# A change to a kernel

A Trainium2 kernel in Tile for eight cores. Each change is traced through the code before it is run; then its result is given, and at the end why.

## The inputs

From the reference program:

~~~python
D_MODEL = 1024
BATCH = 1
SEQ = 512
DEPTH = 1
DEC_BATCH = 1
DEC_SEQ = 512
PAST_LEN = 128
GRID_W = 64
HA = 4
DK_A = 128
DV_A = 128
CONV_K = 5
CHUNK = 64
HB = 8
DH_B = 64
WIN_ROWS = 8
WIN_COLS = 16
N_EXPERTS = 16
EC_FACTOR = 2
D_EXPERT = 2048
RMS_EPS = 1e-6
N_MOD = 6
A_QKV_W = HA * DK_A * 2 + HA * DV_A
A_Z_W = HA * DV_A
A_W = HA * DV_A
B_W = HB * DH_B
IN_WIDTHS = (A_QKV_W, A_Z_W, 2 * HA, 2 * HA, B_W, B_W, B_W, D_MODEL, D_MODEL)
IN_WIDTH = sum(IN_WIDTHS)
kernel_name = "hybrid_deltanet_natten_ec_moe_encoder"
_drawn_inputs = setup_float32
def setup_float32(seed: int = 0) -> dict:
    key = jax.random.key(0)
    ks = jax.random.split(key, 24)
    nrm = lambda k, shp, s: jax.random.normal(k, shp, jnp.float32) * s
    dt = jnp.exp(jax.random.uniform(ks[10], (DEPTH, 2, HA), jnp.float32,
                                    minval=float(np.log(1e-3)), maxval=float(np.log(1e-1))))
    return {
        "x_prompt": nrm(ks[0], (BATCH, SEQ, D_MODEL), 1.0),
        "x_sample": nrm(ks[1], (DEC_BATCH, DEC_SEQ, D_MODEL), 1.0),
        "c_prompt": nrm(ks[2], (BATCH, D_MODEL), 1.0),
        "c_sample": nrm(ks[3], (DEC_BATCH, D_MODEL), 1.0),
        "w_ada": nrm(ks[4], (DEPTH, D_MODEL, N_MOD * D_MODEL), D_MODEL ** -0.5),
        "b_ada": nrm(ks[5], (DEPTH, N_MOD * D_MODEL), 0.02),
        "norm1_g": 1.0 + nrm(ks[6], (DEPTH, D_MODEL), 0.02),
        "w_in": nrm(ks[7], (DEPTH, D_MODEL, IN_WIDTH), D_MODEL ** -0.5),
        "conv_w": nrm(ks[8], (DEPTH, CONV_K, A_QKV_W), CONV_K ** -0.5),
        "a_log": jnp.log(jax.random.uniform(ks[9], (DEPTH, 2, HA), jnp.float32, minval=1.0, maxval=16.0)),
        "dt_bias": dt + jnp.log(-jnp.expm1(-dt)),
        "gn_w": 1.0 + nrm(ks[11], (DEPTH, DV_A), 0.02),
        "rpb": nrm(ks[12], (DEPTH, HB, 2 * WIN_ROWS - 1, 2 * WIN_COLS - 1), 0.02),
        "w_oa": nrm(ks[13], (DEPTH, A_W, D_MODEL), A_W ** -0.5),
        "w_ob": nrm(ks[14], (DEPTH, B_W, D_MODEL), B_W ** -0.5),
        "w_out": nrm(ks[15], (DEPTH, D_MODEL, D_MODEL), D_MODEL ** -0.5),
        "norm2_g": 1.0 + nrm(ks[16], (DEPTH, D_MODEL), 0.02),
        "w_router": nrm(ks[17], (DEPTH, D_MODEL, N_EXPERTS), D_MODEL ** -0.5),
        "w_gate": nrm(ks[18], (DEPTH, N_EXPERTS, D_MODEL, D_EXPERT), D_MODEL ** -0.5),
        "w_up": nrm(ks[19], (DEPTH, N_EXPERTS, D_MODEL, D_EXPERT), D_MODEL ** -0.5),
        "w_down": nrm(ks[20], (DEPTH, N_EXPERTS, D_EXPERT, D_MODEL), D_EXPERT ** -0.5),
        "final_g": 1.0 + nrm(ks[21], (D_MODEL,), 0.02),
    }
def setup_float32(seed=0):
    import zlib
    import numpy as np
    out = dict(_drawn_inputs(seed))
    spreads = {}
    factors = {'norm1_g': 3.298, 'gn_w': 4.468, 'rpb': 7.283, 'norm2_g': 2.814, 'final_g': 2.756}
    for name, (base, spread) in spreads.items():
        noise = np.random.default_rng([zlib.crc32(name.encode()), seed]).standard_normal(out[name].shape)
        drawn = base * np.exp(spread * noise) if base else spread * noise
        out[name] = __import__('jax').numpy.asarray(drawn.astype(out[name].dtype))
    for name, factor in factors.items():
        out[name] = (out[name] * factor).astype(out[name].dtype)
    return out
def setup_inputs():
    return {k: jnp.asarray(v).astype(jnp.bfloat16) for k, v in setup_float32(0).items()}
~~~

## The kernel

This version passes the check below. Parts that the changes do not touch are left out, as marked.

~~~python
import numpy as np
import concourse.bass as bass
from concourse import mybir
F32 = mybir.dt.float32
BF = mybir.dt.bfloat16
F16 = mybir.dt.float16
AF = mybir.ActivationFunctionType
ALU = mybir.AluOpType
AX = mybir.AxisListType.X
RG = [list(range(8))]
EPS = 1e-6
NEG = -1.0e30
def input_shard_spec():
    e8 = ("core_a", "core_b", "hbm")
    h4 = ("core_b", "hbm")
    return {
        "w_ada": (None, None, e8),
        "b_ada": (None, e8),
        "a_log": (None, None, h4),
        "dt_bias": (None, None, h4),
        "rpb": (None, h4, None, None),
        "w_gate": (None, e8, None, None),
# ... lines 23 to 25 left out
def _consts():
# ... lines 27 to 44 left out
    iot = np.tile(i[None, :].astype(np.float64), (n, 1))
# ... lines 46 to 54 left out
    for p in range(8):
# ... lines 56 to 59 left out
        for el in range(2):
            percore[p, 2 * p + el, 8 + el * 128: 8 + (el + 1) * 128] = 1.0
    return c16, clv, c32, percore
def kernel(tc, ins, outs):
    nc = tc.nc
    V, S, T, G, SY = nc.vector, nc.scalar, nc.tensor, nc.gpsimd, nc.sync
# ... lines 66 to 75 left out
    P = es.enter_context(tc.tile_pool(name="P", bufs=1))
    PS = es.enter_context(tc.tile_pool(name="PS", bufs=1, space=bass.MemoryType.PSUM))
    W = es.enter_context(tc.tile_pool(name="W", bufs=1))
    def mm(out, lhsT, rhs, start=True, stop=True, **kw):
        return T.matmul(out, lhsT, rhs, start=start, stop=stop, **kw)
    FR = mybir.dt.float32r
    cnt = [0]
    def ps(shape, tag="mm"):
        cnt[0] += 1
        return PS.tile(shape, F32, name=f"ps{cnt[0]}", tag=tag, bufs={"mm": 4, "nt": 2, "oacc": 1, "sm": 1}[tag])
    def wt(tag="w", dtype=BF, shape=(128, 4096)):
        cnt[0] += 1
        return W.tile(list(shape), dtype, name=f"w{cnt[0]}", tag=tag, bufs=7 if tag == "w" else 1)
    def r4(ap):
        return ap.rearrange("p (t f) -> p t f", t=4)
    def b4(ap):
        return ap.unsqueeze(1).to_broadcast([128, 4, 128])
    def warm(n, tag, dep):
        w_ = ps([128, 512], tag=tag)
        for i in range(n):
            m_ = mm(w_[:], C16[:, 0:128], C16[:, 0:512])
            if i == 0:
                after(m_, dep)
    def after(inst, dep):
        tc.add_manual_dep(inst.ins, dep.ins.name, mybir.DependencyInfo(mybir.DependencyClass.Sync, mybir.DependencyReason.DATA), reason="order")
    def preload(name, dep):
        i_ = S.preload_act_table_set(name)
        after(i_, dep)
        return i_
    PC = P.tile([128, 264], F32, name="PC")
    C16 = P.tile([128, c16n.shape[1]], F16, name="C16")
    C32 = P.tile([128, c32n.shape[1]], F32, name="C32")
    vecA = P.tile([64, 128], BF, name="vecA")
    V.memset(vecA[:], 0.0)
    vecB = P.tile([64, 128], BF, name="vecB")
# ... lines 111 to 117 left out
    def rows(eng, dst, r, nme):
        src = ins[nme]
        n = src.shape[1] // 128
        eng.dma_start(out=dst[r:r + n, :], in_=src[0].rearrange("(k p) -> k p", p=128))
    rows(SY, vecA, 0, "c_prompt")
    rows(S, vecA, 8, "c_sample")
    S.dma_start(out=C16[:], in_=c16d[:])
    for half in range(2):
# ... lines 126 to 130 left out
    for half in range(2):
# ... lines 132 to 138 left out
    BASES = (0, 512, 1024, 1536, 2064, 2576, 3088)
    wA = wt()
    win = {bi: wA[:, bi * 1024:(bi + 1) * 1024].rearrange("p (k n) -> p k n", k=8) for bi in range(4)}
    def loadwin(bi):
        SY.dma_start(out=win[bi], in_=w_in[:, :, bass.ds(BASES[bi] + hd * 128, 128)])
# ... lines 144 to 147 left out
    IOT = C16[:, 384:512]
# ... lines 149 to 152 left out
    NM = C32[:, 512:576]
    SA, SB, S64 = PC[:, 0:1], PC[:, 1:2], PC[:, 2:3]
    epst = P.tile([128, 4], F32, name="epst")
# ... lines 156 to 159 left out
    MH = P.tile([128, 4], F32, name="MH")
    V.memset(MH[:], -0.5)
    EB, ONEB, LQB, EB4 = epst[:, 0:1], epst[:, 1:2], epst[:, 2:3], epst[:, 3:4]
    def rsqrt(out, in_, scale, tmp, bias2=None, eps=None):
        S.activation(tmp, in_, AF.Ln, bias=EB if eps is None else eps, scale=scale)
        if bias2 is None:
            S.activation(out, tmp, AF.Exp, scale=-0.5)
        else:
            S.activation(out, tmp, AF.Exp, scale=-0.5, bias=bias2)
    Mc = tc.tile_pool(name="M", bufs=1)
    M = Mc.__enter__()
    rpbt = M.tile([15, 2, 31], BF, name="rpbt")
    G.dma_start(out=rpbt[:], in_=ins["rpb"][0].rearrange("h a b -> a h b"))
    adt = M.tile([128, 4], BF, name="adt")
    G.dma_start(out=adt[:, 0:2], in_=ins["a_log"][0].rearrange("d o -> o d").to_broadcast([128, 2]))
    G.dma_start(out=adt[:, 2:4], in_=ins["dt_bias"][0].rearrange("d o -> o d").to_broadcast([128, 2]))
    LVt = M.tile([128, 1792], F16, name="LVt")
    LV = [LVt[:, 0:896].rearrange("p (l f) -> p l f", l=7), LVt[:, 896:1792].rearrange("p (l f) -> p l f", l=7)]
    Ec = tc.tile_pool(name="E", bufs=1)
    E = Ec.__enter__()
    ib = E.tile([128, 3, 128], BF, name="ib")
    V.tensor_copy(out=ib[:, 2, :], in_=I16)
    pv = ps([128, 64])
    mm(pv[:], vecA[:], ib[0:64, 2, 0:64])
    vT = M.tile([128, 64], F32, name="vT")
    V.tensor_copy(out=vT[:], in_=pv[:])
    ba_b = vT[:, 16:22]
    ec = E.tile([128, 16], F32, name="ec")
    S.activation(ec[:], vT[:, 0:16], AF.Tanh, scale=0.5)
    V.scalar_tensor_tensor(out=ec[:], in0=ec[:], scalar=1.0, in1=vT[:, 0:16], op0=ALU.add, op1=ALU.mult)
    sct = E.tile([128, 2, 16], F16, name="sct")
    V.tensor_copy(out=sct[:, 0, :], in_=ec[:])
    V.tensor_tensor(out=sct[:, 1, :], in0=ec[:], in1=sct[:, 0, :], op=ALU.subtract)
    sc4 = sct[:].rearrange("p e (q k) -> p e q k", q=2)
    pa = ps([128, 6, 2, 2], tag="sm")
    for j in range(6):
        for k in range(8):
            mm(pa[:, j, :, :], adaw[k // 4][:, k % 4, j * 128:(j + 1) * 128], sc4[:, :, :, k], start=k == 0, stop=k == 7)
    mown = P.tile([128, 6, 2], F32, name="mown")
    mhi = E.tile([128, 6, 2], F32, name="mhi")
    V.tensor_copy(out=mhi[:], in_=pa[:, :, 1, :])
    V.tensor_tensor(out=mhi[:], in0=pa[:, :, 0, :], in1=mhi[:], op=ALU.add)
    V.scalar_tensor_tensor(out=mown[:], in0=mhi[:], scalar=0.5, in1=ba_b.unsqueeze(2).to_broadcast([128, 6, 2]), op0=ALU.mult, op1=ALU.add)
    mall = P.tile([128, 8, 12], F32, name="mall")
    def allgather(dst, src, pat="R p f -> S p R f", kind="repeat"):
        with tc.collective(replica_groups=RG, shared_outs=[dst], sems=1) as cc:
            (recv,) = cc.sems
            inc = cc.remote_dma_broadcast_einops(dst, src, remote_sem=recv, **{kind: pat})
            cc.wait_inc(recv, inc, acquire=[dst])
    allgather(mall[:], mown[:].rearrange("p a b -> p (a b)"))
    def gate(dst, src):
        V.tensor_copy(out=dst, in_=src)
    V.tensor_scalar(out=ib[:, 0, :], in0=I16, scalar1=SA, scalar2=None, op0=ALU.mult)
    V.tensor_scalar(out=ib[:, 1, :], in0=I16, scalar1=SB, scalar2=None, op0=ALU.mult)
    ss = E.tile([128, 8], F32, name="ss")
    junk = E.tile([128, 1024], BF, name="junk", bufs=2)
    t32 = E.tile([128, 8, 512], F32, name="t32")
    rs4 = E.tile([128, 8], F32, name="rs4")
    rt4 = E.tile([128, 4], F32, name="rt4")
    rrow = E.tile([128, 512], F32, name="rrow")
    prs = ps([128, 512], tag="oacc")
    for half in range(2):
        for t in (2 * half, 2 * half + 1):
            S.activation(junk[:], xt[0][:, t, :], AF.Square, accum_out=ss[:, t:t + 1])
            junkv = E.tile([128, 1024], BF, name="junkv", bufs=2)
# ... lines 225 to 227 left out
        V.tensor_scalar(out=rs4[:, hs], in0=ss[:, hs], scalar1=SA, scalar2=None, op0=ALU.mult)
        V.scalar_tensor_tensor(out=rs4[:, hs], in0=ss[:, 4 + 2 * half:6 + 2 * half], scalar=SB, in1=rs4[:, hs], op0=ALU.mult, op1=ALU.add)
        V.tensor_scalar(out=rt4[:, hs], in0=rs4[:, hs], scalar1=1.0 / 1024, scalar2=EPS, op0=ALU.mult, op1=ALU.add)
        G.tensor_tensor(out=rs4[:, 4 + 2 * half:6 + 2 * half], in0=rt4[:, hs], in1=MH[:, 0:2], op=ALU.pow)
        for t in (2 * half, 2 * half + 1):
            prm = mm(prs[:, t * 128:(t + 1) * 128], rs4[:, 4 + t:5 + t].to_broadcast([128, 128]), I32)
        if half == 0:
            prm0 = prm
        V.tensor_copy(out=rrow[:, half * 256:(half + 1) * 256], in_=prs[:, half * 256:(half + 1) * 256])
    pvb_ = ps([128, 64], tag="sm")
    mm(pvb_[:], vecB[:], ib[0:64, 2, 0:64])
    vB = M.tile([128, 64], F32, name="vB")
    V.tensor_copy(out=vB[:], in_=pvb_[:])
    g1, g2, gnw, cw = vB[:, 0:8], vB[:, 8:16], vB[:, 16:17], vB[:, 17:32]
    mods = mall[:].rearrange("p r (j q) -> p (r j) q", q=2)
    ms = P.tile([128, 48], F32, name="ms")
    V.tensor_scalar(out=ms[:], in0=mods[:, :, 0], scalar1=SA, scalar2=None, op0=ALU.mult)
    V.scalar_tensor_tensor(out=ms[:], in0=mods[:, :, 1], scalar=SB, in1=ms[:], op0=ALU.mult, op1=ALU.add)
    A1 = P.tile([128, 8], F32, name="A1")
    V.scalar_tensor_tensor(out=A1[:], in0=ms[:, 8:16], scalar=1.0, in1=g1, op0=ALU.add, op1=ALU.mult)
    xps = []
    for k in range(8):
        pt = ps([128, 512], tag="mm" if k < 4 or k > 5 else "nt")
# ... lines 251 to 253 left out
        xps.append(pt)
    warm(12, "sm", prm0)
    gate(wA[0:1, 1024:1025], mown[0:1, 0, 0:1])
    for bi in (1, 2, 3):
# ... lines 258 to 261 left out
    wvb = M.tile([128, 8, 144], BF, name="wvb")
# ... lines 263 to 267 left out
    wr = P.tile([128, 8, 16], BF, name="wr")
    SY.dma_start(out=wr[:], in_=ins["w_router"][0].rearrange("(k p) n -> p k n", p=128))
    xot = W.tile([128, 4096], BF, name="xot", tag="l0")
    xown = xot[:, 2048:4096].bitcast(F32)
    for q, nme in enumerate(("x_prompt", "x_sample")):
        SY.dma_start(out=xot[:, q * 1024:(q + 1) * 1024], in_=ins[nme][0, bass.ds(hd * 128, 128), :])
    sgtt = W.tile([128, 2048], F32, name="sgt", tag="l1")
    sgt = sgtt[:].rearrange("p (g f) -> p g f", g=16)
    exrt = W.tile([128, 2048], F32, name="exr", tag="l2")
    exrA = exrt[:, 0:1024].rearrange("p (r f) -> p r f", r=8)
    exrBt = P.tile([128, 1024], F32, name="exrB")
    exrs = [exrA, exrBt[:].rearrange("p (r f) -> p r f", r=8)]
    A2 = P.tile([128, 8, 2], F32, name="A2")
    A2o = P.tile([128, 8], F32, name="A2o")
    HP = [hT[:].rearrange("p (k f) -> p k f", k=8), hL[:].rearrange("p (k f) -> p k f", k=8)]
    for k in range(8):
        lastmod = V.scalar_tensor_tensor(out=t32[:, k, :], in0=xps[k][:], scalar=A1[:, k:k + 1], in1=rrow[:], op0=ALU.mult, op1=ALU.mult)
        S.activation(HP[0][:, k, :], t32[:, k, :], AF.Identity, bias=ms[:, k:k + 1])
        if k % 2:
            V.scalar_tensor_tensor(out=HP[1][:, k, :], in0=t32[:, k, :], scalar=ms[:, k:k + 1], in1=HP[0][:, k, :], op0=ALU.add, op1=ALU.subtract)
        else:
            S.activation(t32[:, k, :], t32[:, k, :], AF.Identity, bias=ms[:, k:k + 1])
            G.tensor_tensor(out=HP[1][:, k, :], in0=t32[:, k, :], in1=HP[0][:, k, :], op=ALU.subtract)
    NEGM = []
    for d in range(2):
        t_ = M.tile([128, 128], F32, name=f"ng{d}")
        V.tensor_scalar(out=t_[:], in0=U32[d], scalar1=1.0, scalar2=-NEG, op0=ALU.subtract, op1=ALU.mult)
        NEGM.append(t_)
    U16 = [U16f]
    U16b = M.tile([128, 128], F16, name="U16b")
    V.tensor_copy(out=U16b[:], in_=U32[1])
    U16.append(U16b[:])
    IN16 = M.tile([128, 128], F16, name="IN16")
    V.tensor_scalar(out=IN16[:], in0=I16, scalar1=-1.0, scalar2=None, op0=ALU.mult)
    ONEr = M.tile([128, 128], FR, name="ONEr")
    V.tensor_copy(out=ONEr[:], in_=ONE32)
    NOD = M.tile([128, 128], F32, name="NOD")
    V.tensor_scalar(out=NOD[:], in0=I32, scalar1=-1.0, scalar2=1.0, op0=ALU.mult, op1=ALU.add)
    gnh = M.tile([128, 1], F32, name="gnh")
    after(V.tensor_scalar(out=gnh[:], in0=gnw, scalar1=0.5, scalar2=None, op0=ALU.mult), lastmod)
    vTg2 = P.tile([128, 8], F32, name="vTg2")
    after(V.tensor_copy(out=vTg2[:], in_=g2), lastmod)
    dtb = M.tile([128, 2], F32, name="dtb")
    after(V.tensor_copy(out=dtb[:], in_=adt[:, 2:4]), lastmod)
    nea = M.tile([128, 2], F32, name="nea")
    after(S.activation(nea[:], adt[:, 0:2], AF.Exp), lastmod)
    rpT = E.tile([62, 15], BF, name="rpT")
    pr = ps([62, 15], tag="sm")
    mm(pr[:], rpbt[:].rearrange("a h b -> a (h b)"), ib[0:15, 2, 0:15])
    after(V.tensor_copy(out=rpT[:], in_=pr[:]), lastmod)
    TB = M.tile([128, 15, 64], BF, name="TB")
    for half in range(2):
        ptb = ps([128, 32, 15], tag="nt")
        for c in range(32):
            cc_ = half * 32 + c
            for hh in range(2):
                mm(ptb[hh * 64:(hh + 1) * 64, c, :], J2[:, hh, 63 - cc_:127 - cc_], rpT[:])
        tbi = V.tensor_tensor(out=TB[:, :, half * 32:(half + 1) * 32], in0=ptb[:].rearrange("p c d -> p d c"),
                        in1=NM[:, half * 32:(half + 1) * 32].unsqueeze(1).to_broadcast([128, 15, 32]), op=ALU.add)
        after(tbi, lastmod)
    wgt = []
    for j in range(4):
# ... lines 330 to 347 left out
    def chunk(gsrc=None):
        c = len(ch)
        tg = order[c]
        t_ = W2.tile([128, 4096], BF, name=f"v{c}", tag="v", bufs=6) if tg == "v" else wt(tg)
        el, j = c // 12, c % 12
        if j < 8:
            v_ = t_[:].rearrange("p (k n) -> p k n", k=8)
            src = (wg_src if j % 2 == 0 else wu_src)[el][:, :, (j // 2) * 512:(j // 2 + 1) * 512]
        else:
            v_ = t_[:].rearrange("p (k n) -> p k n", k=4)
            src = wd_src[el][:, (j - 8) * 4:(j - 7) * 4, :]
        if gsrc is not None:
            G.tensor_copy(out=t_[0:1, 0:1], in_=gsrc)
        SY.dma_start(out=v_, in_=src)
        ch.append(v_)
    for _ in range(2):
        chunk()
    hown = M.tile([128, 2, 8, 128], F16, name="hown")
    Ec.__exit__(None, None, None)
    Dc = tc.tile_pool(name="D", bufs=1)
    D = Dc.__enter__()
    def dt(name, shape=(128, 512), dtype=F32, tag=None, bufs=1):
        cnt[0] += 1
        return D.tile(list(shape), dtype, name=f"{name}_{cnt[0]}", tag=tag or name, bufs=bufs)
    def proj(bi, tag="mm"):
        p_ = ps([128, 512], tag=tag)
        for k in range(8):
            for e in range(2):
                mm(p_[:], win[bi][:, k, :], HP[e][:, k, :], start=k == 0 and e == 0, stop=k == 7 and e == 1)
        return p_
    tanhs = []
    def conv(bi, p_):
        a = dt("pc", bufs=2)
        V.tensor_scalar(out=a[:], in0=p_[:], scalar1=cw[:, bi * 5 + 2:bi * 5 + 3], scalar2=None, op0=ALU.mult)
        for s_ in (-2, -1, 1, 2):
            lo, hi = max(0, -s_), 512 - max(0, s_)
            V.scalar_tensor_tensor(out=a[:, lo:hi], in0=p_[:, lo + s_:hi + s_], scalar=cw[:, bi * 5 + 2 + s_:bi * 5 + 3 + s_],
                                   in1=a[:, lo:hi], op0=ALU.mult, op1=ALU.add)
        th = dt("th", bufs=2)
        tanhs.append(S.activation(th[:], a[:], AF.Tanh, scale=0.5))
        y = dt(f"y{bi}")
        V.scalar_tensor_tensor(out=y[:], in0=th[:], scalar=1.0, in1=a[:], op0=ALU.add, op1=ALU.mult)
        return y
    qbd = dt("qbd", (128, 2, 8, 128), F16)
    G.memset(qbd[:], 0.0)
# ... lines 393 to 411 left out
    V.scalar_tensor_tensor(out=zs[:], in0=thz[:], scalar=1.0, in1=pz[:], op0=ALU.add, op1=ALU.mult)
# ... lines 413 to 416 left out
        V.tensor_copy(out=ba16[:, :, 2 * j:2 * j + 2].rearrange("p c t -> p t c"), in_=pvbs[j][:, :, 128:144])
# ... lines 418 to 420 left out
        V.tensor_copy(out=bt[:, d, :], in_=ba16[:, bass.ds(hd + 4 * d, 1), :].rearrange("p o t -> p (o t)"))
        V.tensor_scalar(out=al[:, d, :], in0=ba16[:, bass.ds(hd + 8 + 4 * d, 1), :].rearrange("p o t -> p (o t)"),
                        scalar1=dtb[:, d:d + 1], scalar2=None, op0=ALU.add)
    beta = dt("beta", (128, 2, 4))
    tb_ = S.activation(beta[:], bt[:], AF.Tanh, scale=0.5)
    V.tensor_scalar(out=beta[:], in0=beta[:], scalar1=0.5, scalar2=0.5, op0=ALU.mult, op1=ALU.add)
    pl6 = preload("natural_log_exp_and_others", tb_)
    for i_ in tanhs:
        after(pl6, i_)
    def natten():
        pq = proj(4, "nt")
        q32 = dt("pe", bufs=2)
        V.tensor_scalar(out=q32[:], in0=pq[:], scalar1=0.125, scalar2=None, op0=ALU.mult)
        for hh in range(2):
            hs = slice(hh * 64, (hh + 1) * 64)
            qv = q32[hs, :].rearrange("p (i c) -> p i c", i=8)
            S.copy(out=qbd[hs, 0, :, hs], in_=qv)
            V.tensor_tensor(out=qbd[hs, 1, :, hs], in0=qv, in1=qbd[hs, 0, :, hs], op=ALU.subtract)
        yield
        pk_ = proj(5, "nt")
        kb = dt("kb", (128, 2, 512), F16)
        S.copy(out=kb[:, 0, :], in_=pk_[:])
        V.tensor_tensor(out=kb[:, 1, :], in0=pk_[:], in1=kb[:, 0, :], op=ALU.subtract)
        yield
        yield
        exB = M.tile([128, 8, 128], F32, name="exB")
        prev = None
        PTq = {}
        def tail(i, pe, dg):
            ptp = ps([128, 4, 128], "nt")
            for t in range(4):
                T.transpose(ptp[:, t, :], pe[:, t * 128:(t + 1) * 128], I32)
            if i % 2 == 0:
                PTq[i // 2] = dt("PT", (128, 4, 2, 128))
            (V.tensor_copy if i % 2 else S.copy)(out=PTq[i // 2][:, :, i % 2, :], in_=ptp[:])
        for i in range(9):
            if i < 8:
# ... lines 458 to 462 left out
                V.tensor_tensor_reduce(out=pe[:], in0=psc[:], in1=TB[:, 7 - i:15 - i, :].rearrange("p a b -> p (a b)"), scale=-1.0, scalar=3.0e38,
                                       op0=ALU.add, op1=ALU.min, accum_out=mx[:])
                sm = dt("sm", (128, 1), bufs=3)
                S.activation(pe[:], pe[:], AF.Exp, bias=mx[:], scale=-1.0, accum_out=sm[:])
                V.reciprocal(out=sm[:], in_=sm[:])
                S.mul(out=pe[:], in_=pe[:], mul=sm[:])
                cur = (i, pe, None)
            yield
# ... lines 471 to 486 left out
    def gates():
        for g4 in range(4):
            pg = ps([128, 4, 128], "oacc")
            for f in range(4):
                for k in range(8):
                    for e in range(2):
                        mm(pg[:, f, :], wgt[g4][:, k, f * 128:(f + 1) * 128], hown[:, e, k, :], start=k == 0 and e == 0, stop=k == 7 and e == 1)
                if f % 2 == 1 and f < 3:
                    yield
            S.copy(out=sgt[:, g4 * 4:(g4 + 1) * 4, :], in_=pg[:])
            yield
    def xresid():
        ibs = dt("ibs", (128, 2, 128), BF)
        V.tensor_scalar(out=ibs[:, 0, :], in0=I16, scalar1=SA, scalar2=None, op0=ALU.mult)
        V.tensor_scalar(out=ibs[:, 1, :], in0=I16, scalar1=SB, scalar2=None, op0=ALU.mult)
        for half in range(2):
            p_ = ps([128, 4, 128], "nt")
            for f in range(4):
                for q in range(2):
                    k = half * 4 + f
                    mm(p_[:, f, :], xot[:, q * 1024 + k * 128:q * 1024 + (k + 1) * 128], ibs[:, q, :], start=q == 0, stop=q == 1)
            S.copy(out=xown[:, half * 512:(half + 1) * 512], in_=p_[:].rearrange("p a b -> p (a b)"))
            yield
    def fillers():
        yield from natten()
        yield from xresid()
    fill = fillers()
    gfill = gates()
    def fl(n=1):
        for _ in range(0):
            next(fill, None)
# ... lines 518 to 520 left out
    for bi in range(2):
        sqb = dt("sr", dtype=FR, bufs=2)
        after(S.activation(sqb[:], ys[bi][:], AF.Square), pl6)
        pss = ps([128, 512])
        mm(pss[:], ONEr[:], sqb[:])
        rn = dt("pc", bufs=2)
        rsqrt(rn[:], pss[:], 1.0, rn[:], bias2=LQB if bi == 0 else None, eps=EB4)
        V.tensor_tensor(out=ys[bi][:], in0=ys[bi][:], in1=rn[:], op=ALU.mult)
        fl()
    qn, kn = yq, yk
    aa = dt("aa", (128, 2, 4))
    after(S.activation(aa[:], al[:], AF.Abs), pl6)
    S.activation(aa[:], aa[:], AF.Exp, scale=-1.0)
    S.activation(aa[:], aa[:], AF.Ln, bias=ONEB)
    V.scalar_tensor_tensor(out=aa[:], in0=al[:], scalar=0.0, in1=aa[:], op0=ALU.max, op1=ALU.add)
    gg = dt("gg", (128, 2, 4))
    for d in range(2):
        V.tensor_scalar(out=gg[:, d, :], in0=aa[:, d, :], scalar1=nea[:, d:d + 1], scalar2=-1.0, op0=ALU.mult, op1=ALU.mult)
    gh = dt("gh", (128, 2, 2, 4), F16)
    V.tensor_copy(out=gh[:, 0], in_=gg[:])
    V.tensor_tensor(out=gh[:, 1], in0=gg[:], in1=gh[:, 0], op=ALU.subtract)
    pgc = ps([128, 2, 8], tag="sm")
    for d in range(2):
        mm(pgc[:, d, 0:4], U32[d], gg[:, d, :])
        mm(pgc[:, d, 4:8], ONE32, gg[:, d, :])
    gc = dt("gc", (128, 2, 8))
    V.tensor_copy(out=gc[:], in_=pgc[:])
    dec = dt("dec", (128, 2, 4))
    S.activation(dec[:], gc[:, :, 4:8], AF.Exp)
    kpc = dt("kpc", (128, 2, 4))
    V.tensor_tensor(out=kpc[:], in0=gc[:, :, 4:8], in1=gc[:, :, 0:4], op=ALU.subtract)
    S.activation(kpc[:], kpc[:], AF.Exp)
    beg = dt("beg", (128, 2, 4))
    S.activation(beg[:], gc[:, :, 0:4], AF.Exp)
    V.tensor_scalar(out=beg[:], in0=beg[:], scalar1=-1.0, scalar2=None, op0=ALU.mult)
# ... lines 556 to 563 left out
    V.tensor_tensor(out=r4(kk[:]), in0=pkk[:], in1=b4(NOD[:]), op=ALU.mult)
# ... lines 565 to 567 left out
    def late(d):
        dd, em = dds[d]
        w_ = dt(f"qkd{d}")
        G.tensor_tensor(out=w_[:], in0=qk[:], in1=dd[:], op=ALU.mult)
        qkd.append(w_)
        q_ = dt(f"qg{d}")
        G.tensor_tensor(out=q_[:], in0=qn[:], in1=em[:], op=ALU.mult)
        qg.append(q_)
        G.tensor_tensor(out=r4(A32[d][:]), in0=r4(A32[d][:]), in1=b4(I32), op=ALU.add)
    for d in range(2):
        prb = ps([128, 512])
        for t in range(4):
            for e in range(2):
                mm(prb[:, t * 128:(t + 1) * 128], gh[:, e, d, t:t + 1].to_broadcast([128, 128]), U16[d], start=e == 0, stop=e == 1)
        dd = dt("ed", bufs=4)
        for t in range(4):
            V.scalar_tensor_tensor(out=dd[:, t * 128:(t + 1) * 128], in0=prb[:, t * 128:(t + 1) * 128], scalar=gc[:, d, t:t + 1],
                                   in1=NEGM[d][:], op0=ALU.subtract, op1=ALU.min)
        S.activation(dd[:], dd[:], AF.Exp)
        em = dt("ed", bufs=4)
# ... lines 588 to 598 left out
    def level(d, lv):
        cm = dt(f"cm{d}", dtype=F16, bufs=2)
        (G if lv > 2 else V).tensor_tensor(out=r4(cm[:]), in0=r4(M16[d][:]), in1=b4(LV[d][:, lv, :]), op=ALU.mult)
        return cm
    X, XT = [None, None], [None, None]
    I4 = b4(I16)
    for d in range(2):
# ... lines 606 to 611 left out
        xt_ = dt(f"XT{d}", dtype=F16, bufs=2)
        V.tensor_tensor(out=r4(x_[:]), in0=I4, in1=r4(cm[:]), op=ALU.subtract)
        V.tensor_tensor(out=r4(xt_[:]), in0=I4, in1=r4(pw[:]), op=ALU.subtract)
        X[d], XT[d] = x_, xt_
    kpr, kbg, vb = [], [], []
    tok = {}
    def tokens():
        for nme, src in (("k", kn), ("v", yv)):
            p_ = ps([128, 4, 128])
            for t in range(4):
                T.transpose(p_[:, t, :], src[:, t * 128:(t + 1) * 128], I32)
            for d in range(2):
                if nme == "k":
                    for lst, cf, tg in ((kpr, kpc, "kpr"), (kbg, beg, "kbg")):
                        a = dt(f"{tg}{d}", (128, 4, 128))
                        V.tensor_tensor(out=a[:], in0=p_[:], in1=cf[:, d, :].unsqueeze(2).to_broadcast([128, 4, 128]), op=ALU.mult)
                        lst.append(a)
                elif d == 0:
                    a = dt("vb", (128, 4, 128))
                    S.mul(out=a[:], in_=p_[:], mul=0.5)
                    vb.extend([a, a])
            yield
    tk = tokens()
    for lv in range(1, 7):
# ... lines 636 to 646 left out
        for d in range(2):
# ... lines 648 to 652 left out
            xn_ = dt(f"X{d}", dtype=F16, bufs=2)
            V.tensor_tensor(out=xn_[:], in0=X[d][:], in1=pz_[:], op=ALU.subtract)
            py = ps([128, 512])
            for t in range(4):
# ... lines 657 to 663 left out
            else:
                V.tensor_tensor(out=xtn[:], in0=XT[d][:], in1=py[:], op=ALU.subtract)
            XT[d] = xtn
            X[d] = xn_
# ... lines 668 to 673 left out
    for d in range(2):
# ... lines 675 to 677 left out
            mm(pr_[:, sl], A32[d][:, sl], XT[d][:, sl])
        rt = dt(f"M{d}", dtype=F16)
        V.tensor_tensor(out=r4(rt[:]), in0=I4, in1=r4(pr_[:]), op=ALU.subtract)
        prs_.append(rt)
    fl()
    for d in range(2):
        px_ = ps([128, 512])
        for t in range(4):
            sl = slice(t * 128, (t + 1) * 128)
            mm(px_[:, sl], XT[d][:, sl], I32, start=True, stop=False)
            mm(px_[:, sl], prs_[d][:, sl], X[d][:, sl], start=False, stop=True)
        x1_ = dt("th", bufs=2)
        S.copy(out=x1_[:], in_=px_[:])
        X[d] = x1_
    fl()
    wT = []
    for d in range(2):
        pw = ps([128, 512])
        for t in range(4):
            sl = slice(t * 128, (t + 1) * 128)
            mm(pw[:, sl], kbg[d][:, t, :], X[d][:, sl])
        w_ = dt("sr", bufs=2)
        (S.copy if d else V.tensor_copy)(out=w_[:], in_=pw[:])
        wT.append(w_)
    for _ in range(60):
        next(fill, None)
    po = ps([128, 512])
    seen = {}
    S32 = [None, None]
    smt = ps([128, 4, 128], tag="sm")
    def omm(c, lhsT, rhs):
        seen[0] = seen.get(0, 0) + 1
        mm(po[:, c * 128:(c + 1) * 128], lhsT, rhs, start=seen[0] == 1, stop=seen[0] == 14, skip_group_check=True)
    for step in range(4):
        vns = []
        for d in range(2):
            c = step if d == 0 else 3 - step
            sl = slice(c * 128, (c + 1) * 128)
            pv_ = smt[:, d, :]
            mm(pv_, X[d][:, sl], vb[d][:, c, :], start=True, stop=step == 0)
            if step > 0:
                mm(pv_, wT[d][:, sl], S32[d][:], start=False, stop=True)
            vn = dt(f"vn{d}", (128, 128), bufs=2)
            if d:
                S.mul(out=vn[:], in_=pv_, mul=beta[:, d, c:c + 1])
            else:
                V.tensor_scalar(out=vn[:], in0=pv_, scalar1=beta[:, d, c:c + 1], scalar2=None, op0=ALU.mult)
            vns.append(vn)
            if step > 0:
                omm(c, S32[d][:], qg[d][:, sl])
        for d in range(2):
            c = step if d == 0 else 3 - step
            sl = slice(c * 128, (c + 1) * 128)
            if step < 3:
                pd = smt[:, 2 + d, :]
                mm(pd, kpr[d][:, c, :], vns[d][:])
                sn = dt(f"S32{d}", (128, 128), bufs=2)
                if step == 0:
                    V.tensor_copy(out=sn[:], in_=pd)
                else:
                    V.scalar_tensor_tensor(out=sn[:], in0=S32[d][:], scalar=dec[:, d, c:c + 1], in1=pd, op0=ALU.mult, op1=ALU.add)
                S32[d] = sn
            omm(c, vns[d][:], qkd[d][:, sl])
        fl(2)
    exA = M.tile([128, 8, 128], F32, name="exA")
    osq = dt("ed", dtype=FR, bufs=4)
    S.activation(osq[:], po[:], AF.Square)
    pos = ps([128, 512])
    mm(pos[:], ONEr[:], osq[:])
    orn = dt("ed", bufs=4)
    rsqrt(orn[:], pos[:], 1.0 / 128, orn[:])
    ot = dt("ed", bufs=4)
    V.scalar_tensor_tensor(out=ot[:], in0=po[:], scalar=gnh[:], in1=orn[:], op0=ALU.mult, op1=ALU.mult)
    V.tensor_tensor(out=exA[:, 0:4, :], in0=r4(ot[:]), in1=r4(zs[:]), op=ALU.mult)
    exAcp = S.copy(out=exA[:, 4:8, :], in_=exA[:, 0:4, :])
    allgather(exrs[0], exA[:], "R p S f -> S p R f", kind="rearrange")
    for _ in range(60):
        next(fill, None)
    for _ in range(20):
        next(gfill, None)
    Dc.__exit__(None, None, None)
    Mc.__exit__(None, None, None)
    P2c = tc.tile_pool(name="P2", bufs=1)
    P2 = P2c.__enter__()
    W2c = tc.tile_pool(name="W2", bufs=1)
    W2 = W2c.__enter__()
    fg = P2.tile([128, 1024], BF, name="fg")
    S.dma_start(out=fg[:], in_=ins["final_g"].rearrange("(o f) -> o f", o=1).to_broadcast([128, 1024]))
    Fc = tc.tile_pool(name="F", bufs=1)
    F = Fc.__enter__()
    while len(ch) < 9:
        chunk(gsrc=exrA[0:1, 0, 0:1])
    after(S.activation(sgt[:, 8:16, :], sgt[:, 8:16, :], AF.Tanh, scale=0.5), exAcp)
    after(S.activation(sgt[:, 0:8, :], sgt[:, 0:8, :], AF.Tanh, scale=0.5), exAcp)
    oab = F.tile([128, 2, 2, 4, 128], F16, name="oab")
    def take(br):
        src = exrs[br][:, bass.ds(sq_ * 4, 4), :]
        V.tensor_copy(out=oab[:, 0, br], in_=src)
        V.tensor_tensor(out=oab[:, 1, br], in0=src, in1=oab[:, 0, br], op=ALU.subtract)
    def outproj(br, half):
        p_ = ps([128, 4, 128], tag="mm")
        for f in range(4):
            fc = half * 4 + f
            for h_ in range(4):
                for e in range(2):
                    mm(p_[:, f, :], wo[br][:, h_, fc * 128:(fc + 1) * 128], oab[:, e, br, h_, :], start=h_ == 0 and e == 0, stop=h_ == 3 and e == 1)
        return p_
    take(1)
    tB = []
    for half in range(2):
        p_ = outproj(1, half)
        t_ = F.tile([128, 4, 128], F32, name=f"tB{half}")
        V.scalar_tensor_tensor(out=t_[:], in0=sgt[:, 8 + half * 4:12 + half * 4, :], scalar=1.0, in1=p_[:], op0=ALU.add, op1=ALU.mult)
        tB.append(t_)
    grow = []
    def growrow():
        off = 40
        gr = P2.tile([128, 1024], F32, name="grow1")
        for half in range(2):
            pgr = ps([128, 512], tag="nt")
            for f in range(4):
                dgm = O.tile([128, 128], F32, name="dgm", bufs=2)
                V.tensor_scalar(out=dgm[:], in0=I32, scalar1=ms[:, off + half * 4 + f:off + half * 4 + f + 1], scalar2=None, op0=ALU.mult)
                mm(pgr[:, f * 128:(f + 1) * 128], ONE32, dgm[:])
            S.copy(out=gr[:, half * 512:(half + 1) * 512], in_=pgr[:])
        grow.append(gr)
    g1c = F.tile([128, 8], F32, name="g1c")
    V.tensor_scalar(out=g1c[:], in0=ms[:, 16:24], scalar1=0.5, scalar2=None, op0=ALU.mult)
    for q in range(2):
        V.scalar_tensor_tensor(out=A2[:, :, q], in0=mods[:, 32:40, q], scalar=1.0, in1=vTg2[:], op0=ALU.add, op1=ALU.mult)
    V.scalar_tensor_tensor(out=A2o[:], in0=ms[:, 32:40], scalar=1.0, in1=vTg2[:], op0=ALU.add, op1=ALU.mult)
    wr32 = F.tile([128, 8, 16], F32, name="wr32")
    wrA = F.tile([128, 8, 16], F32, name="wrA")
    V.tensor_copy(out=wr32[:], in_=wr[:])
    V.tensor_tensor(out=wrA[:], in0=wr32[:], in1=A2o[:].unsqueeze(2).to_broadcast([128, 8, 16]), op=ALU.mult)
    plc = ps([128, 16], tag="sm")
    for k in range(8):
        mm(plc[:], ms[:, 24 + k:25 + k].to_broadcast([128, 128]), wr32[:, k, :], start=k == 0, stop=k == 7)
    lgc = F.tile([128, 16], F32, name="lgc")
    V.tensor_copy(out=lgc[:], in_=plc[:])
    pmsg = P.tile([128, 144], F32, name="pmsg")
    V.memset(pmsg[:], 0.0)
    take(0)
    mT = F.tile([128, 2, 8, 128], F16, name="mT")
    for half in range(2):
        p_ = outproj(0, half)
        hs = slice(half * 4, half * 4 + 4)
        t1 = F.tile([128, 4, 128], F32, name="t1", bufs=2)
        V.scalar_tensor_tensor(out=t1[:], in0=sgt[:, hs, :], scalar=1.0, in1=p_[:], op0=ALU.add, op1=ALU.mult)
        V.tensor_tensor(out=t1[:], in0=t1[:], in1=tB[half][:], op=ALU.add)
        S.copy(out=mT[:, 0, hs, :], in_=t1[:])
        V.tensor_tensor(out=mT[:, 1, hs, :], in0=t1[:], in1=mT[:, 0, hs, :], op=ALU.subtract)
    x1 = P2.tile([128, 1024], F32, name="x1")
    st = P.tile([128, 12], F32, name="st")
    xn2 = P2.tile([128, 1024], F16, name="xn2")
    x1T = F.tile([128, 8, 128], F32, name="x1T")
    xoT = xown.rearrange("p (k t) -> p k t", k=8)
    pm = [ps([128, 4, 128], tag="nt") for _ in range(2)]
    for kh in range(2):
        for n in range(2):
            for f in range(4):
                for k in range(kh * 4, kh * 4 + 4):
                    for e in range(2):
                        mm(pm[n][:, f, :], wout[k // 4][:, k % 4, (n * 4 + f) * 128:(n * 4 + f + 1) * 128], mT[:, e, k, :],
                           start=kh == 0 and f == 0 and k == 0 and e == 0, stop=kh == 1 and f == 3 and k == 7 and e == 1, skip_group_check=True)
    pss_ = ps([128, 1], tag="oacc")
    for n in range(2):
        for f in range(4):
            k = n * 4 + f
            V.scalar_tensor_tensor(out=x1T[:, k, :], in0=pm[n][:, f, :], scalar=g1c[:, k:k + 1], in1=xoT[:, k, :], op0=ALU.mult, op1=ALU.add)
        sqx = F.tile([128, 4, 128], F32, name="sqx", bufs=2)
        S.activation(sqx[:], x1T[:, n * 4:n * 4 + 4, :], AF.Square)
        for f in range(4):
            mm(pss_[:], sqx[:, f, :], ONE32[:, 0:1], start=n == 0 and f == 0, stop=n == 1 and f == 3)
    V.tensor_scalar(out=st[:, 2:3], in0=pss_[:], scalar1=1.0 / 1024, scalar2=EPS, op0=ALU.mult, op1=ALU.add)
    G.tensor_tensor(out=st[:, 3:4], in0=st[:, 2:3], in1=MH[:, 0:1], op=ALU.pow)
    pl = ps([128, 16], tag="sm")
    for k in range(8):
        plm = mm(pl[:], x1T[:, k, :], wrA[:, k, :], start=k == 0, stop=k == 7)
    lg = F.tile([128, 16], F32, name="lg")
    V.scalar_tensor_tensor(out=lg[:], in0=pl[:], scalar=st[:, 3:4], in1=lgc[:], op0=ALU.mult, op1=ALU.add)
    pr_ = pmsg[:, 0:16]
    V.tensor_reduce(out=st[:, 5:6], in_=lg[:], axis=AX, op=ALU.max, negate=True)
    S.activation(pr_, lg[:], AF.Exp, bias=st[:, 5:6], accum_out=st[:, 6:7])
    V.reciprocal(out=st[:, 6:7], in_=st[:, 6:7])
    V.tensor_scalar(out=pr_, in0=pr_, scalar1=st[:, 6:7], scalar2=None, op0=ALU.mult)
    ppt = ps([16, 128], tag="sm")
    T.transpose(ppt[:], pr_, I32)
    S.copy(out=pmsg[0:16, 16:144], in_=ppt[:])
    for n in range(2):
        pT = ps([128, 4, 128])
        for f in range(4):
            T.transpose(pT[:, f, :], x1T[:, n * 4 + f, :], I32)
        sl = slice(n * 512, (n + 1) * 512)
        S.activation(xn2[:, sl], pT[:].rearrange("p a b -> p (a b)"), AF.Copy, scale=st[:, 3:4])
        V.tensor_copy(out=x1[:, sl], in_=pT[:].rearrange("p a b -> p (a b)"))
    Fc.__exit__(None, None, None)
    Oc = tc.tile_pool(name="O", bufs=1)
    O = Oc.__enter__()
    pall = O.tile([128, 8, 144], F32, name="pall")
    allgather(pall[:], pmsg[:])
    xall = O.tile([128, 8, 1024], F16, name="xall")
    allgather(xall[:], xn2[:])
    growrow()
    warm(14, "oacc", plm)
    pcol = O.tile([128, 8, 2], F32, name="pcol")
    V.tensor_copy(out=pcol[:], in_=pall[:, :, bass.ds(pid * 2, 2)])
    while len(ch) < 16:
        chunk(gsrc=pall[0:1, 0, 0:1])
    ncol = O.tile([128, 8, 2], F32, name="ncol")
    V.tensor_scalar(out=ncol[:], in0=pcol[:], scalar1=-1.0, scalar2=None, op0=ALU.mult)
    rank = O.tile([128, 8, 2], F32, name="rank")
    for q in range(2):
        for el in range(2):
            pb = ps([128, 512])
            pbm = mm(pb[:], PC[0:16, 8 + el * 128:8 + (el + 1) * 128], pall[0:16, q * 4:(q + 1) * 4, 16:144])
            for t in range(4):
                j = q * 4 + t
                if el == 0:
                    jk = O.tile([128, 512], BF, name="jk")
                    V.tensor_scalar(out=jk[:], in0=pb[:], scalar1=pcol[:, j, el:el + 1], scalar2=None,
                                    op0=ALU.is_gt, op1=ALU.add, accum_out=rank[:, j, el:el + 1])
                else:
                    jka = O.tile([128, 512], BF, name="jka")
                    lastsign = S.activation(jka[:], pb[:], AF.Sign, bias=ncol[:, j, el:el + 1], accum_out=rank[:, j, el:el + 1])
    warm(16, "oacc", pbm)
    mk = O.tile([128, 2, 4, 2], F16, name="mk")
    mkv = mk[:].rearrange("p q t e -> p (q t) e")
    V.tensor_scalar(out=mkv[:, :, 0], in0=rank[:, :, 0], scalar1=64.0, scalar2=None, op0=ALU.is_lt)
    V.tensor_scalar(out=mkv[:, :, 1], in0=rank[:, :, 1], scalar1=-384.0, scalar2=None, op0=ALU.is_lt)
    preload("silu_and_others", lastsign)
    pcs = ps([128, 2, 4, 2], tag="sm")
    mm(pcs[:].rearrange("p q t e -> p (q t e)"), U16f, mk[:].rearrange("p q t e -> p (q t e)"), start=True, stop=False, skip_group_check=True)
    for dd_ in range(1, 4):
        mm(pcs[:, :, dd_:4, :], ONE16, mk[:, :, 0:4 - dd_, :], start=False, stop=dd_ == 3, skip_group_check=True)
    slot = P.tile([128, 16], F32, name="slot")
    V.scalar_tensor_tensor(out=slot[:], in0=pcs[:].rearrange("p q t e -> p (q t e)"), scalar=999.0,
                           in1=mk[:].rearrange("p q t e -> p (q t e)"), op0=ALU.add, op1=ALU.mult)
    V.tensor_scalar(out=slot[:], in0=slot[:], scalar1=-1000.0, scalar2=None, op0=ALU.add)
    OH = O.tile([128, 16, 64], F16, name="OH")
    for q in range(2):
        V.tensor_tensor(out=OH[:, q * 8:q * 8 + 8, :], in0=IOT[:, 0:64].unsqueeze(1).to_broadcast([128, 8, 64]),
                        in1=slot[:, q * 8:q * 8 + 8].unsqueeze(2).to_broadcast([128, 8, 64]), op=ALU.is_equal)
    xe = O.tile([128, 8, 2, 2, 64], F16, name="xe")
    for k in range(8):
        px = ps([128, 2, 2, 64])
        for q in range(2):
            for t in range(4):
                j = (q * 4 + t) * 2
                mm(px[:, q, :, :], xall[:, q * 4 + t, k * 128:(k + 1) * 128], OH[:, j:j + 2, :], start=t == 0, stop=t == 3)
        V.tensor_scalar(out=xe[:, k, :, 0, :], in0=px[:, 0, :, :], scalar1=A2[:, k, 0:1], scalar2=mods[:, 24 + k, 0:1],
                        op0=ALU.mult, op1=ALU.add)
        S.activation(xe[:, k, :, 1, :], px[:, 1, :, :], AF.Identity, bias=mods[:, 24 + k, 1:2], scale=A2[:, k, 1:2])
    sall = P.tile([128, 8, 16], F32, name="sall")
    allgather(sall[:], slot[:])
    ph = O.tile([128, 16, 2], F16, name="ph")
    pcf = pcol[:].rearrange("p r e -> p (r e)")
    V.tensor_copy(out=ph[:, :, 0], in_=pcf)
    V.tensor_tensor(out=ph[:, :, 1], in0=pcf, in1=ph[:, :, 0], op=ALU.subtract)
    pgw = ps([128, 2, 2], tag="sm")
    for el in range(2):
        for q in range(2):
# ... lines 940 to 942 left out
    gw2 = P.tile([128, 2, 2], F32, name="gw2")
    V.tensor_copy(out=gw2[:], in_=pgw[:])
    gw = P.tile([128, 2], F32, name="gw")
    V.tensor_tensor(out=gw[:], in0=gw2[:, :, 0], in1=gw2[:, :, 1], op=ALU.add)
    cb = O.tile([128, 16, 128], F16, name="cb")
    def onehots():
        so = O.tile([128, 8, 2], F32, name="so")
        V.tensor_scalar(out=so[:], in0=sall[:, :, bass.ds(pid * 2, 2)], scalar1=S64, scalar2=None, op0=ALU.add)
        for g4 in range(4):
            pt = ps([128, 4, 128], tag="nt")
            for f in range(4):
                j = g4 * 4 + f
                oc = O.tile([128, 128], F16, name="oc", bufs=3)
                V.tensor_scalar(out=oc[:], in0=IOT, scalar1=so[:].rearrange("p r e -> p (r e)")[:, j:j + 1], scalar2=None, op0=ALU.is_equal)
                mm(pt[:, f, :], oc[:], I16)
            V.tensor_copy(out=cb[:, g4 * 4:(g4 + 1) * 4, :], in_=pt[:])
            yield
    oh = onehots()
    yall0 = []
    py = [None, None]
    def combine(el, n, src, start, stop):
        for r_ in range(8):
            mm(py[n][:], cb[:, r_ * 2 + el, :], src[:, r_, :], start=start and r_ == 0, stop=stop and r_ == 7)
    for el in range(2):
        heT = O.tile([128, 16, 128], F16, name="heT")
        for f4 in range(4):
# ... lines 969 to 975 left out
            sg_ = O.tile([128, 4, 128], F32, name="sgm", bufs=2)
            S.activation(sg_[:], pg[:], AF.Silu)
            V.tensor_tensor(out=heT[:, f4 * 4:f4 * 4 + 4, :], in0=pu[:], in1=sg_[:], op=ALU.mult)
            for _ in range(2):
                if len(ch) < 24:
                    chunk()
            if el == 1:
                next(oh, None)
        ye = [O.tile([128, 512], F16, name=f"ye{el}_{n}") for n in range(2)]
        if el == 0:
            pd = [ps([128, 512], tag="nt") for _ in range(2)]
            for f in range(16):
                for n in range(2):
                    mm(pd[n][:], heT[:, f, :], ch[8 + f // 4][:, f % 4, n * 512:(n + 1) * 512], start=f == 0, stop=f == 15)
            for n in range(2):
                V.tensor_scalar(out=ye[n][:], in0=pd[n][:], scalar1=gw[:, el:el + 1], scalar2=None, op0=ALU.mult)
                yt = W2.tile([128, 8, 512], F16, name="yt0", tag="v", bufs=6) if n == 0 else W.tile([128, 8, 512], F16, name="yt1", tag="l0")
                yall0.append(yt)
                allgather(yt[:], ye[n][:])
        else:
            py = [ps([128, 512], tag="oacc"), ps([128, 512], tag="sm")]
            for n in range(2):
                pd_ = ps([128, 512], tag="nt")
                for f in range(16):
                    mm(pd_[:], heT[:, f, :], ch[20 + f // 4][:, f % 4, n * 512:(n + 1) * 512], start=f == 0, stop=f == 15)
                V.tensor_scalar(out=ye[n][:], in0=pd_[:], scalar1=gw[:, el:el + 1], scalar2=None, op0=ALU.mult)
                allgather(xall[:, :, n * 512:(n + 1) * 512], ye[n][:])
                combine(0, n, yall0[n], True, False)
    x2 = O.tile([128, 1024], F32, name="x2")
    for n in range(2):
        sl = slice(n * 512, (n + 1) * 512)
        combine(1, n, xall[:, :, sl], False, True)
        V.tensor_tensor(out=x2[:, sl], in0=py[n][:], in1=grow[0][:, sl], op=ALU.mult)
        V.tensor_tensor(out=x2[:, sl], in0=x2[:, sl], in1=x1[:, sl], op=ALU.add)
        jk3 = O.tile([128, 512], BF, name="jk3")
        S.activation(jk3[:], x2[:, sl], AF.Square, accum_out=st[:, 7 + n:8 + n])
    V.tensor_tensor(out=st[:, 9:10], in0=st[:, 7:8], in1=st[:, 8:9], op=ALU.add)
    V.tensor_scalar(out=st[:, 11:12], in0=st[:, 9:10], scalar1=1.0 / 1024, scalar2=EPS, op0=ALU.mult, op1=ALU.add)
    G.tensor_tensor(out=st[:, 10:11], in0=st[:, 11:12], in1=MH[:, 0:1], op=ALU.pow)
    fo = O.tile([128, 1024], BF, name="fo")
    fall = xall[:].bitcast(BF)
    for n in range(2):
        sl = slice(n * 512, (n + 1) * 512)
        V.scalar_tensor_tensor(out=fo[:, sl], in0=x2[:, sl], scalar=st[:, 10:11], in1=fg[:, sl], op0=ALU.mult, op1=ALU.mult)
    allgather(fall, fo[:])
    for q in range(2):
        for t in range(4):
            (SY if t % 2 == 0 else S).dma_start(out=outs[q][0, t * 128:(t + 1) * 128, :], in_=fall[:, q * 4 + t, :])
    Oc.__exit__(None, None, None)
    W2c.__exit__(None, None, None)
    P2c.__exit__(None, None, None)
    es.close()
~~~

## The check

Each version is built for the chip and then run in the instruction-level simulator with its race detector on. The run must end, and the outputs must be finite and agree with the reference within bounds. A version can fail by a data race, a semaphore race, a deadlock, NaN or inf, wrong values, a read of memory that it has not written, or a refusal by the build. The simulator fills memory that was never written with NaN and refuses most reads of bytes that still belong to an earlier tile. Tile gives a tile its slot at its first write; tiles of one tag take their slots in the order in which the code first writes them, while other ready work may be reordered; a deadlock over slots is found when the kernel is built.

## Change 1, to the kernel above

~~~diff
--- before.py
+++ after.py
@@ -701,6 +701,20 @@
         wT.append(w_)
     for _ in range(60):
         next(fill, None)
+    g1c = P.tile([128, 8], F32, name="g1c")
+    V.tensor_scalar(out=g1c[:], in0=ms[:, 16:24], scalar1=0.5, scalar2=None, op0=ALU.mult)
+    for q in range(2):
+        V.scalar_tensor_tensor(out=A2[:, :, q], in0=mods[:, 32:40, q], scalar=1.0, in1=vTg2[:], op0=ALU.add, op1=ALU.mult)
+    V.scalar_tensor_tensor(out=A2o[:], in0=ms[:, 32:40], scalar=1.0, in1=vTg2[:], op0=ALU.add, op1=ALU.mult)
+    wr32 = P.tile([128, 8, 16], F32, name="wr32")
+    wrA = P.tile([128, 8, 16], F32, name="wrA")
+    V.tensor_copy(out=wr32[:], in_=wr[:])
+    V.tensor_tensor(out=wrA[:], in0=wr32[:], in1=A2o[:].unsqueeze(2).to_broadcast([128, 8, 16]), op=ALU.mult)
+    plc = ps([128, 16], tag="sm")
+    for k in range(8):
+        mm(plc[:], ms[:, 24 + k:25 + k].to_broadcast([128, 128]), wr32[:, k, :], start=k == 0, stop=k == 7)
+    lgc = P.tile([128, 16], F32, name="lgc")
+    V.tensor_copy(out=lgc[:], in_=plc[:])
     po = ps([128, 512])
     seen = {}
     S32 = [None, None]
@@ -739,7 +753,7 @@
                 S32[d] = sn
             omm(c, vns[d][:], qkd[d][:, sl])
         fl(2)
-    exA = M.tile([128, 8, 128], F32, name="exA")
+    exA = dt("PT", (128, 8, 128))
     osq = dt("ed", dtype=FR, bufs=4)
     S.activation(osq[:], po[:], AF.Square)
     pos = ps([128, 512])
@@ -769,11 +783,11 @@
         chunk(gsrc=exrA[0:1, 0, 0:1])
     after(S.activation(sgt[:, 8:16, :], sgt[:, 8:16, :], AF.Tanh, scale=0.5), exAcp)
     after(S.activation(sgt[:, 0:8, :], sgt[:, 0:8, :], AF.Tanh, scale=0.5), exAcp)
-    oab = F.tile([128, 2, 2, 4, 128], F16, name="oab")
+    oab = P.tile([128, 2, 2, 4, 128], F16, name="oab")
     def take(br):
         src = exrs[br][:, bass.ds(sq_ * 4, 4), :]
         V.tensor_copy(out=oab[:, 0, br], in_=src)
-        V.tensor_tensor(out=oab[:, 1, br], in0=src, in1=oab[:, 0, br], op=ALU.subtract)
+        return V.tensor_tensor(out=oab[:, 1, br], in0=src, in1=oab[:, 0, br], op=ALU.subtract)
     def outproj(br, half):
         p_ = ps([128, 4, 128], tag="mm")
         for f in range(4):
@@ -784,10 +798,13 @@
         return p_
     take(1)
     tB = []
+    pB = [outproj(1, half) for half in range(2)]
+    take0 = take(0)
     for half in range(2):
-        p_ = outproj(1, half)
+        p_ = pB[half]
         t_ = F.tile([128, 4, 128], F32, name=f"tB{half}")
-        V.scalar_tensor_tensor(out=t_[:], in0=sgt[:, 8 + half * 4:12 + half * 4, :], scalar=1.0, in1=p_[:], op0=ALU.add, op1=ALU.mult)
+        tbi = V.scalar_tensor_tensor(out=t_[:], in0=sgt[:, 8 + half * 4:12 + half * 4, :], scalar=1.0, in1=p_[:], op0=ALU.add, op1=ALU.mult)
+        after(tbi, take0)
         tB.append(t_)
     grow = []
     def growrow():
@@ -801,23 +818,8 @@
                 mm(pgr[:, f * 128:(f + 1) * 128], ONE32, dgm[:])
             S.copy(out=gr[:, half * 512:(half + 1) * 512], in_=pgr[:])
         grow.append(gr)
-    g1c = F.tile([128, 8], F32, name="g1c")
-    V.tensor_scalar(out=g1c[:], in0=ms[:, 16:24], scalar1=0.5, scalar2=None, op0=ALU.mult)
-    for q in range(2):
-        V.scalar_tensor_tensor(out=A2[:, :, q], in0=mods[:, 32:40, q], scalar=1.0, in1=vTg2[:], op0=ALU.add, op1=ALU.mult)
-    V.scalar_tensor_tensor(out=A2o[:], in0=ms[:, 32:40], scalar=1.0, in1=vTg2[:], op0=ALU.add, op1=ALU.mult)
-    wr32 = F.tile([128, 8, 16], F32, name="wr32")
-    wrA = F.tile([128, 8, 16], F32, name="wrA")
-    V.tensor_copy(out=wr32[:], in_=wr[:])
-    V.tensor_tensor(out=wrA[:], in0=wr32[:], in1=A2o[:].unsqueeze(2).to_broadcast([128, 8, 16]), op=ALU.mult)
-    plc = ps([128, 16], tag="sm")
-    for k in range(8):
-        mm(plc[:], ms[:, 24 + k:25 + k].to_broadcast([128, 128]), wr32[:, k, :], start=k == 0, stop=k == 7)
-    lgc = F.tile([128, 16], F32, name="lgc")
-    V.tensor_copy(out=lgc[:], in_=plc[:])
     pmsg = P.tile([128, 144], F32, name="pmsg")
     V.memset(pmsg[:], 0.0)
-    take(0)
     mT = F.tile([128, 2, 8, 128], F16, name="mT")
     for half in range(2):
         p_ = outproj(0, half)
~~~

### Trace

1. The diff, hunk by hunk.
- Hunk 1 moves the block `g1c`, `A2`, `A2o`, `wr32`, `wrA`, `plc`, `lgc` ahead of `po`; `g1c`, `wr32`, `wrA`, `lgc` go from pool F to pool P; `plc` uses PSUM tag "sm".
- Hunk 2 moves `exA` [128,8,128] F32 from pool M to pool D, tag "PT".
- Hunk 3 moves `oab` from F to P; `take` returns its last instruction.
- Hunk 4 issues both `outproj(1, half)` first (tag "mm"), then `take(0)`, and orders the `tB` writes after `take0`.
- Hunk 5 removes the old block and the old `take(0)` call.

2. Inputs of the moved block. Does it read anything not yet written? `ms` is written from `mods` after `allgather(mall[:], ...)`. `vTg2` is written by `V.tensor_copy(out=vTg2[:], in_=g2)`. `wr` is loaded by `SY.dma_start(out=wr[:], ...)`. `A2` and `A2o` are declared in P before the modulation loop and have their first write here. All of these precede the new position. Indices are unchanged: k=0 reads `ms[:, 24:25]`, k=4 `ms[:, 28:29]`, k=7 `ms[:, 31:32]`, inside 48 columns. The readers (`x1T`, `pl`, `lg`, `xe`) lie after D and M close, and P outlives both.

3. Tag "sm", one buffer. The order of first writes becomes `pgc`, `plc`, `smt`, then `pl`. Can the slot cycle? `pgc` is released after `V.tensor_copy(out=gc[:], in_=pgc[:])`, far upstream. `plc` is released after `V.tensor_copy(out=lgc[:], in_=plc[:])`, which depends only on the eight matmuls, which need `ms` and `wr32`. Neither depends on `smt`. Any "sm" tile inside the unprinted part of `natten` is traced before `plc`, in the 60 `next(fill, None)` calls. `plc` opens with `start=k == 0` on all 128 partitions, `smt` opens each group with `start=True`, so inherited written-bits play no part.

4. Is `fill` drained before `exA`? The printed yields: three before the loop, at least one on each of nine trips, two in `xresid`, 14 in all. The rest of `natten` is left out. 60 calls exceed the printed count fourfold, so on the printed lines `natten` is fully traced before the DeltaNet recurrence.

5. Tag "PT", one buffer. `PTq[i // 2] = dt("PT", (128, 4, 2, 128))` is 4·2·128·4 = 4096 bytes per partition. `exA` is 8·128·4 = 4096 bytes, the same size, so D does not grow. Tiles: i=0 creates PTq[0], i=2 PTq[1], i=4 PTq[2], i=6 PTq[3]; `exA` is the fifth. It waits for the release of PTq[3], whose readers belong to `natten` and take nothing from `ot` or `zs`. No cycle follows from the printed lines. Stale bytes? `exA[:, 0:4, :]` is written by the `tensor_tensor`, `exA[:, 4:8, :]` by `exAcp`; all eight blocks are written under the name `exA` before `allgather(exrs[0], exA[:], ...)` reads them.

6. Lifetime of `exA` as a remote-DMA source. The collective ends in `cc.wait_inc(recv, inc, acquire=[dst])`, which names the destination only. Who next writes the source bytes? `exA` is the last "PT" tile, so no D tile follows in that slot. The next owners come from P2, W2, F or O, opened after `Dc.__exit__` and `Mc.__exit__`, which stand on adjacent lines. In M, `exA` was freed at the same point. What differs is the address: the bytes now lie in D's range, so another later tile lands on them. The broadcast instruction takes `src` as an operand, so it is an accessor that the release of the tile depends on, and a later pool's first write waits for that release. The printed lines give no write that bypasses it.

7. `oab` in P. In F its first write had to wait for the space left by M and D; in P `take(1)` depends only on `exrs[1]`, the P tile `exrB`. The write of `exrs[1]` is not among the printed lines; it is traced inside `natten` ahead of `take(1)`, and this read has not moved in program order. `oab` is no remote destination, so an earlier write touches no other core. `take(1)` fills `oab[:, 0, 1]` and `oab[:, 1, 1]`; `outproj(1, ·)` reads `oab[:, e, 1, h_, :]` for e 0..1, h_ 0..3, exactly those bytes.

8. The reorder in hunk 4. `take(0)` reads `exrs[0]`, acquired by the allgather above, and writes `oab[:, ·, 0]`. If dependencies are kept per tile, it waits for the `outproj(1, ·)` matmuls, which need only `take(1)`, `wo[1]` and PSUM slots. Direction of the manual edge: `after(inst, dep)` makes `tbi` wait for `take0`, as in `after(tbi, lastmod)`. `take0` is traced before both `tbi`, and does not read `tB`, so the edge points backwards in program order and forms no loop. On VectorE the neighbours are `take(1)`, `take(0)`, `tbi` 0, `tbi` 1, each starting at partition 0.

9. Tag "mm", four buffers. Before this point `po` and `pos` are released after `ot` and `orn`. Then pB[0], pB[1], `outproj(0,0)`, `outproj(0,1)` make four tiles of 2 KiB, one bank each. pB[0] and pB[1] are held until `tbi`, which needs `take0`, the `sgt[:, 8:16, :]` Tanh and an F slot. None of those needs an "mm" slot: `gates` uses "oacc". The count is four against four, and even a waiting `outproj(0, ·)` is freed by `tbi`. Inside a bank, f=0..3 are complete groups in sequence; per the Trainium skill, PSUM — Partial Sum Buffer, a start clears bits, not data, so finished columns survive.

10. Space. P grows by `g1c` 32 B, `wr32` 512 B, `wrA` 512 B, `lgc` 64 B, `oab` 2·2·4·128·2 = 4096 B: 5216 B. During the M+D phase M loses 4096 B, so the net is +1120 B. During the M+E phase, if a pool is sized whole, the net is also +1120 B. During the F phase the same 5216 B leave F: net zero. During the O phase nothing offsets it: +5216 B. Printed O-phase tiles: W 7·8192 + 3·8192 = 81920; W2 6·8192 = 49152; P2 2048+4096+4096+2048 = 12288; O: `pall` 4608, `xall` 16384, `dgm` 1024, `jk`,`jka`,`jk3` 3072, `OH` 2048, `xe` 4096, `cb` 4096, `oc` 768, `heT` 4096, `sgm` 4096, `ye` 4096, `x2` 4096, `fo` 2048, small ones about 400: near 54900. Sum about 198300 B. P adds `PC` 1056, `exrB` 4096, `pmsg` 576, `sall` 512, `mall` 384, small tiles near 1300, plus 5216: about 13100, before `C16` (at least 1024) and `C32` (at least 2304). That reaches about 214700 B. The Trainium skill, SBUF — State Buffer, gives about 208 KiB = 212992 B usable of 229376 B active.

11. Resolving step 10. The baseline by the same sum is about 209500 B, under about 208 KiB, so the passing code is consistent with that limit. The new total exceeds it by about 1700 B on lower bounds for `C16` and `C32`. One assumption is soft: `bufs=7` and `bufs=6` are printed, `wt` gives other tags one buffer each, and the unprinted constant widths only add. The overflow stands unless the allocator offers the full 224 KiB; the kernel issues GpSimd DMAs, which use the descriptor scratch. The true constant widths would put the baseline itself nearer the limit, and a baseline above about 208 KiB would mean a higher limit.

12. Weighing. Ordering, slots and first writes close in steps 2 to 9; `exA` reuse closes on the pool release. The space sum puts the O phase past the usable size once 5216 B stay resident in P, and that is met at build time on every schedule. The forecast is a refusal for space, with a pass as the alternative if the limit is larger.

Verdict before the run: the build refuses it (chance of passing: 42 in 100).

### Result

The version was refused by the build.

~~~text
ValueError: Not enough space for pool "O" with 53.59375 kb per partition, max_allocated=0 in MemoryType.SB. There was 51.125 kb per partition left
Pool allocated at kernel.py:955
~~~

## Trying a fix

Steps 10 and 11 found this: `P` keeps 5216 B more, so pool "O" needs 53.59375 kb (54880 B) where 51.125 kb (52352 B) is left. At least 2528 B must return; `cb`, 4096 B, can take the slot of `oab`, dead after `outproj(0, ·)`.

~~~diff
--- before.py
+++ after.py
@@ -784,5 +784,5 @@
     after(S.activation(sgt[:, 8:16, :], sgt[:, 8:16, :], AF.Tanh, scale=0.5), exAcp)
     after(S.activation(sgt[:, 0:8, :], sgt[:, 0:8, :], AF.Tanh, scale=0.5), exAcp)
-    oab = P.tile([128, 2, 2, 4, 128], F16, name="oab")
+    oab = P.tile([128, 2, 2, 4, 128], F16, name="oab", tag="oab")
     def take(br):
         src = exrs[br][:, bass.ds(sq_ * 4, 4), :]
@@ -947,5 +947,5 @@
     gw = P.tile([128, 2], F32, name="gw")
     V.tensor_tensor(out=gw[:], in0=gw2[:, :, 0], in1=gw2[:, :, 1], op=ALU.add)
-    cb = O.tile([128, 16, 128], F16, name="cb")
+    cb = P.tile([128, 16, 128], F16, name="cb", tag="oab")
     def onehots():
         so = O.tile([128, 8, 2], F32, name="so")
~~~

Both tiles hold 4096 B, so `P` does not grow and "O" falls to 50784 B, 1568 B under what is left. The first write of `cb` in `onehots` waits for the last `outproj(0, ·)` matmul, which needs nothing from `cb`, so no slot cycle arises. The remaining risk is a fault of the reordering or of `exA` in tag "PT" that the refusal hid; the trace found none. Chance of passing: 85 in 100.

The patched version passed the check.

The run confirms that every pool now fits and that the slot `cb` shares with `oab` brings no deadlock, race or wrong value; the patched version was not run on a chip. The patch cures the refusal. All hunks of change 1 stay, none proven alone. It gives up no printed overlap: `cb` already came after F, where `outproj(0, ·)` ends. Pool `O` has only 1568 B spare.

## Why change 1 failed

The rule comes from the message: a pool must fit, whole, in the SBUF left beside the pools still open, here P, W, P2 and W2. Pool O is unchanged by change 1.

What protected these lines before was the close of F: `Fc.__exit__` returned `g1c`, `wr32`, `wrA`, `lgc` and `oab` before `Oc` opened. By subtraction (not run), the passing kernel left 57568 B, 2688 B more than O asks.

On a chip. The build refuses this version, so no program exists and nothing reaches a chip.

The trace in hindsight. The forecast was right, by the real cause: step 10, "During the O phase nothing offsets it: +5216 B", with O "near 54900" (true 54880). Step 11 closed it on lower bounds for the unprinted `C16`, `C32` widths and on step 10's rough "small tiles near 1300"; its "about 1700 B" is 2528 B by the message, which does not print the limit but shows that O does not fit under it.

Step 8 holds. Step 11's "`wt` gives other tags one buffer each" is true of `wt`; `xot`, `sgt`, `exr` get their single buffer from `W.tile` with the pool's `bufs=1`, and the bytes agree.

Steps 4, 5 and 7 rested on left-out `natten` lines; the patched version keeps those hunks and passes. No second fault showed.

To carry over. When tiles move, with slots of their own, from a pool that closes early into one that stays open, count their bytes in every phase in which the longer-lived pool is open, including phases whose own pools the diff never touches, and compare the fullest phase with the usable SBUF per partition.
